# mLSTM phase: query/key and key/value chunks kept resident in SBUF and shared by both scan directions, with the block loops unrolled

A Trainium2 kernel in raw Bass, reviewed for correctness before it was run.

## The reference

~~~python
import jax
import jax.numpy as jnp
from jax import lax
import numpy as np
D_MODEL = 1024
BATCH = 1
SEQ = 256
DEPTH = 2
DEC_BATCH = 1
DEC_SEQ = 2048
PAST_LEN = 128
GRID_W = 64
HEAD_DIM = 64
NORM_EPS = 1e-6
MLSTM_HEADS = 4
MLSTM_W = MLSTM_HEADS * HEAD_DIM
MLSTM_CHUNK = 128
CONV_K = 3
FGATE_BIAS = 3.0
GQA_Q_HEADS = 6
GQA_KV_HEADS = 2
GQA_W = GQA_Q_HEADS * HEAD_DIM
GQA_KV_W = GQA_KV_HEADS * HEAD_DIM
AXIS_DIM = HEAD_DIM // 2
ROPE_THETA = 10000.0
Q_BLOCK = 128
DIL_PATTERNS = ((128, 1), (512, 4), (2048, 16))
DIL_HEADS_PER_GROUP = 2
DIL_HEADS = DIL_HEADS_PER_GROUP * len(DIL_PATTERNS)
DIL_W = DIL_HEADS * HEAD_DIM
MIX_W = MLSTM_W + GQA_W + DIL_W
IN_SPLITS = (MLSTM_W, MLSTM_W, MLSTM_W, MLSTM_W, 4 * MLSTM_HEADS, MLSTM_W,
             GQA_W, GQA_KV_W, GQA_KV_W, GQA_W,
             DIL_W, DIL_W, DIL_W, DIL_W)
IN_COLS = sum(IN_SPLITS)
kernel_name = 'hybrid_mlstm_gqa_dilated_encoder'
F32 = jnp.float32
def rms_norm(x, g):
    xf = x.astype(F32)
    y = xf * lax.rsqrt(jnp.mean(xf * xf, axis=-1, keepdims=True) + NORM_EPS)
    return (y * g.astype(F32)).astype(x.dtype)
def head_rms(a, g):
    return a * lax.rsqrt(jnp.mean(a * a, axis=-1, keepdims=True) + NORM_EPS) * g.astype(F32)
def to_heads(a, n):
    B, T, _ = a.shape
    return a.reshape(B, T, n, -1).transpose(0, 2, 1, 3)
def from_heads(a):
    B, H, T, D = a.shape
    return a.transpose(0, 2, 1, 3).reshape(B, T, H * D)
def centred_dwconv(x, w, b):
    K = w.shape[0]
    p = K // 2
    T = x.shape[1]
    xp = jnp.pad(x, ((0, 0), (p, p), (0, 0)))
    out = xp[:, 0:T] * w[0].astype(F32)
    for j in range(1, K):
        out = out + xp[:, j:j + T] * w[j].astype(F32)
    return out + b.astype(F32)
def axial_rope(T):
    rows = T // GRID_W
    r, c = jnp.meshgrid(jnp.arange(rows), jnp.arange(GRID_W), indexing='ij')
    r = r.reshape(-1).astype(F32)
    c = c.reshape(-1).astype(F32)
    inv = ROPE_THETA ** (-jnp.arange(0, AXIS_DIM, 2, dtype=F32) / AXIS_DIM)
    ang = jnp.concatenate([r[:, None] * inv, c[:, None] * inv], axis=-1)
    return jnp.cos(ang), jnp.sin(ang)
def apply_rope(x, cos, sin):
    half = HEAD_DIM // 2
    x1, x2 = x[..., :half], x[..., half:]
    return jnp.concatenate([x1 * cos - x2 * sin, x1 * sin + x2 * cos], axis=-1)
def alibi_slopes():
    return jnp.exp2(-8.0 * jnp.arange(1, DIL_HEADS + 1, dtype=F32) / DIL_HEADS)
def mlstm_scan(q, k, v, i_pre, f_pre):
    B, H, T, Dh = q.shape
    L = MLSTM_CHUNK
    nc = T // L
    log_f = jax.nn.log_sigmoid(f_pre)
    def chunks(a):
        return jnp.moveaxis(a.reshape(B, H, nc, L, *a.shape[3:]), 2, 0)
    causal = jnp.tril(jnp.ones((L, L), dtype=bool))
    def step(carry, xs):
        C, n, m = carry
        qc, kc, vc, ic, fc = xs
        bcum = jnp.cumsum(fc, axis=-1)
        b_tot = bcum[..., -1]
        d_intra = jnp.where(causal, bcum[..., :, None] - bcum[..., None, :] + ic[..., None, :], -jnp.inf)
        d_inter = bcum + m[..., None]
        m_row = jnp.maximum(d_inter, jnp.max(d_intra, axis=-1))
        w_intra = jnp.exp(d_intra - m_row[..., None]) * jnp.einsum('bhld,bhsd->bhls', qc, kc)
        w_inter = jnp.exp(d_inter - m_row)
        num = (w_inter[..., None] * jnp.einsum('bhld,bhde->bhle', qc, C)
               + jnp.einsum('bhls,bhse->bhle', w_intra, vc))
        den = w_inter * jnp.einsum('bhld,bhd->bhl', qc, n) + jnp.sum(w_intra, axis=-1)
        h = num / jnp.maximum(jnp.abs(den), jnp.exp(-m_row))[..., None]
        g = b_tot[..., None] - bcum + ic
        m_new = jnp.maximum(b_tot + m, jnp.max(g, axis=-1))
        decay = jnp.exp(b_tot + m - m_new)
        kw = jnp.exp(g - m_new[..., None])[..., None] * kc
        C_new = decay[..., None, None] * C + jnp.einsum('bhsd,bhse->bhde', kw, vc)
        n_new = decay[..., None] * n + jnp.sum(kw, axis=2)
        return (C_new, n_new, m_new), h
    init = (jnp.zeros((B, H, Dh, Dh), F32), jnp.zeros((B, H, Dh), F32), jnp.zeros((B, H), F32))
    xs = (chunks(q), chunks(k), chunks(v), chunks(i_pre), chunks(log_f))
    _, hs = lax.scan(step, init, xs)
    return jnp.moveaxis(hs, 0, 2).reshape(B, H, T, Dh)
def mlstm_mixer(q, k, v, o, gates, z, conv_w, conv_b, out_gain):
    qk = jax.nn.silu(centred_dwconv(jnp.concatenate([q, k], axis=-1), conv_w, conv_b))
    q, k = jnp.split(qk, 2, axis=-1)
    qh = to_heads(q, MLSTM_HEADS)
    kh = to_heads(k, MLSTM_HEADS) * HEAD_DIM ** -0.5
    vh = to_heads(v, MLSTM_HEADS)
    i_f, f_f, i_b, f_b = jnp.split(jnp.swapaxes(gates, 1, 2), 4, axis=1)
    h_fwd = mlstm_scan(qh, kh, vh, i_f, f_f)
    rev = lambda t: jnp.flip(t, axis=2)
    h_bwd = rev(mlstm_scan(rev(qh), rev(kh), rev(vh), rev(i_b), rev(f_b)))
    h = jax.nn.sigmoid(to_heads(o, MLSTM_HEADS)) * (h_fwd + h_bwd)
    hn = h * lax.rsqrt(jnp.mean(h * h, axis=-1, keepdims=True) + NORM_EPS)
    return from_heads(hn) * out_gain.astype(F32) * jax.nn.silu(z)
def gqa_mixer(q, k, v, z, q_norm, k_norm, cos, sin):
    B, T, _ = q.shape
    G = GQA_Q_HEADS // GQA_KV_HEADS
    qh = apply_rope(head_rms(to_heads(q, GQA_Q_HEADS), q_norm), cos, sin) * HEAD_DIM ** -0.5
    kh = apply_rope(head_rms(to_heads(k, GQA_KV_HEADS), k_norm), cos, sin)
    vh = to_heads(v, GQA_KV_HEADS)
    nb = T // Q_BLOCK
    qb = jnp.moveaxis(qh.reshape(B, GQA_KV_HEADS, G, nb, Q_BLOCK, HEAD_DIM), 3, 0)
    def attend(qblk):
        s = jnp.einsum('bkgqd,bksd->bkgqs', qblk, kh)
        p = jax.nn.softmax(s, axis=-1)
        return jnp.einsum('bkgqs,bksd->bkgqd', p, vh)
    ob = lax.map(attend, qb)
    o = jnp.moveaxis(ob, 0, 3).reshape(B, GQA_Q_HEADS, T, HEAD_DIM)
    return from_heads(o) * jax.nn.silu(z)
def dilated_branch(q, k, v, slopes, dilation, n_side):
    B, H, T, Dh = q.shape
    S = T // dilation
    nblk = -(-S // n_side)
    pad = nblk * n_side - S
    def gather_blocks(a):
        a = jnp.swapaxes(a.reshape(B, H, S, dilation, Dh), 2, 3)
        a = jnp.pad(a, ((0, 0), (0, 0), (0, 0), (0, pad), (0, 0)))
        return a.reshape(B, H, dilation, nblk, n_side, Dh)
    qb, kb, vb = gather_blocks(q), gather_blocks(k), gather_blocks(v)
    def band(a):
        ap = jnp.pad(a, ((0, 0), (0, 0), (0, 0), (1, 1), (0, 0), (0, 0)))
        return jnp.concatenate([ap[:, :, :, :-2], ap[:, :, :, 1:-1], ap[:, :, :, 2:]], axis=4)
    kw, vw = band(kb), band(vb)
    qi = jnp.arange(n_side)[:, None]
    kj = jnp.arange(3 * n_side)[None, :]
    rel = kj - n_side - qi
    key_pos = jnp.arange(nblk)[:, None, None] * n_side + (kj - n_side)[None]
    valid = (jnp.abs(rel) <= n_side)[None] & (key_pos >= 0) & (key_pos < S)
    bias = -slopes[:, None, None, None, None] * (jnp.abs(rel) * dilation).astype(F32)
    s = jnp.einsum('bhrnqd,bhrnkd->bhrnqk', qb, kw) * HEAD_DIM ** -0.5 + bias
    s = jnp.where(valid, s, -jnp.inf)
    lse = jax.nn.logsumexp(s, axis=-1)
    o = jnp.einsum('bhrnqk,bhrnkd->bhrnqd', jnp.exp(s - lse[..., None]), vw)
    def scatter_back(a, rest):
        a = a.reshape(B, H, dilation, nblk * n_side, *rest)[:, :, :, :S]
        return jnp.swapaxes(a, 2, 3).reshape(B, H, T, *rest)
    return scatter_back(o, (Dh,)), scatter_back(lse, ())
def dilated_mixer(q, k, v, z, slopes):
    qh, kh, vh = to_heads(q, DIL_HEADS), to_heads(k, DIL_HEADS), to_heads(v, DIL_HEADS)
    outs, lses = [], []
    for g, (window, dilation) in enumerate(DIL_PATTERNS):
        sl = slice(g * DIL_HEADS_PER_GROUP, (g + 1) * DIL_HEADS_PER_GROUP)
        o_g, l_g = dilated_branch(qh[:, sl], kh[:, sl], vh[:, sl], slopes[sl], dilation, window // (2 * dilation))
        outs.append(o_g)
        lses.append(l_g)
    alpha = jax.nn.softmax(jnp.stack(lses, axis=0), axis=0)
    o = jnp.concatenate([outs[g] * alpha[g][..., None] for g in range(len(DIL_PATTERNS))], axis=1)
    return from_heads(o) * jax.nn.silu(z)
def mixer_layer(h, w_in, gate_bias, conv_w, conv_b, out_gain, q_norm, k_norm, w_out, cos, sin, slopes):
    proj = jnp.matmul(h, w_in).astype(F32)
    cuts = [int(c) for c in np.cumsum(IN_SPLITS)[:-1]]
    (mq, mk, mv, mo, mg, mz, gq, gk, gv, gz, dq, dk, dv, dz) = jnp.split(proj, cuts, axis=-1)
    a = mlstm_mixer(mq, mk, mv, mo, mg + gate_bias.astype(F32), mz, conv_w, conv_b, out_gain)
    b = gqa_mixer(gq, gk, gv, gz, q_norm, k_norm, cos, sin)
    c = dilated_mixer(dq, dk, dv, dz, slopes)
    mixed = jnp.concatenate([a, b, c], axis=-1).astype(w_out.dtype)
    return jnp.matmul(mixed, w_out)
def trunk(x, norm_pre, w_in, mlstm_gate_bias, mlstm_conv_w, mlstm_conv_b, mlstm_out_gain,
          gqa_q_norm, gqa_k_norm, w_out, norm_post):
    T = x.shape[1]
    cos, sin = axial_rope(T)
    slopes = alibi_slopes()
    for l in range(DEPTH):
        h = rms_norm(x, norm_pre[l])
        y = mixer_layer(h, w_in[l], mlstm_gate_bias[l], mlstm_conv_w[l], mlstm_conv_b[l], mlstm_out_gain[l],
                        gqa_q_norm[l], gqa_k_norm[l], w_out[l], cos, sin, slopes)
        x = x + rms_norm(y, norm_post[l]).astype(x.dtype)
    return x
def setup_inputs(seed: int = 0) -> dict:
    key = jax.random.key(seed)
    ks = jax.random.split(key, 12)
    nrm = lambda k, s: jax.random.normal(k, s, dtype=F32)
    gate_mask = jnp.asarray(np.repeat(np.array([0.0, 1.0, 0.0, 1.0], np.float32), MLSTM_HEADS))
    return {
        'x_prompt': nrm(ks[0], (BATCH, SEQ, D_MODEL)),
        'x_sample': nrm(ks[1], (DEC_BATCH, DEC_SEQ, D_MODEL)),
        'norm_pre': 1.0 + 0.02 * nrm(ks[2], (DEPTH, D_MODEL)),
        'w_in': nrm(ks[3], (DEPTH, D_MODEL, IN_COLS)) * D_MODEL ** -0.5,
        'mlstm_gate_bias': FGATE_BIAS * gate_mask + 0.1 * nrm(ks[4], (DEPTH, 4 * MLSTM_HEADS)),
        'mlstm_conv_w': nrm(ks[5], (DEPTH, CONV_K, 2 * MLSTM_W)) * CONV_K ** -0.5,
        'mlstm_conv_b': 0.02 * nrm(ks[6], (DEPTH, 2 * MLSTM_W)),
        'mlstm_out_gain': 1.0 + 0.02 * nrm(ks[7], (DEPTH, MLSTM_W)),
        'gqa_q_norm': 1.0 + 0.02 * nrm(ks[8], (DEPTH, HEAD_DIM)),
        'gqa_k_norm': 1.0 + 0.02 * nrm(ks[9], (DEPTH, HEAD_DIM)),
        'w_out': nrm(ks[10], (DEPTH, MIX_W, D_MODEL)) * MIX_W ** -0.5,
        'norm_post': 1.0 + 0.02 * nrm(ks[11], (DEPTH, D_MODEL)),
    }
def reference(x_prompt, x_sample, norm_pre, w_in, mlstm_gate_bias, mlstm_conv_w, mlstm_conv_b,
              mlstm_out_gain, gqa_q_norm, gqa_k_norm, w_out, norm_post):
    y_prompt = trunk(x_prompt, norm_pre, w_in, mlstm_gate_bias, mlstm_conv_w, mlstm_conv_b,
                     mlstm_out_gain, gqa_q_norm, gqa_k_norm, w_out, norm_post)
    y_sample = trunk(x_sample, norm_pre, w_in, mlstm_gate_bias, mlstm_conv_w, mlstm_conv_b,
                     mlstm_out_gain, gqa_q_norm, gqa_k_norm, w_out, norm_post)
    return (y_prompt, y_sample)
_drawn_inputs = setup_inputs
def setup_inputs(seed=0):
    import zlib
    import numpy as np
    out = dict(_drawn_inputs(seed))
    spreads = {}
    factors = {'gqa_q_norm': 8.0, 'gqa_k_norm': 8.0}
    for name, (base, spread) in spreads.items():
        noise = np.random.default_rng([zlib.crc32(name.encode()), seed]).standard_normal(out[name].shape)
        drawn = base * np.exp(spread * noise) if base else spread * noise
        out[name] = jnp.asarray(drawn.astype(out[name].dtype))
    for name, factor in factors.items():
        out[name] = (out[name] * factor).astype(out[name].dtype)
    return out
~~~

## The kernel before

This version passed the check below.

Parts that the change does not touch are left out, as marked.

~~~python
from contextlib import ExitStack
import numpy as np
import concourse.bass as bass
from concourse import mybir
F32 = mybir.dt.float32
F32R = mybir.dt.float32r
ALU = mybir.AluOpType
ACT = mybir.ActivationFunctionType
AX = mybir.AxisListType
P = 128
D_MODEL = 1024
KT = D_MODEL // P
SEQ, DEC_SEQ = 256, 2048
TOK = SEQ + DEC_SEQ
NT = TOK // P
NTP = SEQ // P
DEPTH = 2
HD = 64
EPS = 1e-6
DMA = 16
CT_MQ, CT_MK, CT_MV = 0, 2, 4
CT_Z, CT_MO = 6, 14
CT_GQ, CT_GK, CT_GV = 16, 19, 20
CT_GATES = 21
CT_DILATED = 22
NCT = 31
CHUNK = 384
NCH = TOK // CHUNK
GQ_HEADS, KV_HEADS = 6, 2
GQ_PER_KV = GQ_HEADS // KV_HEADS
QC = 512
NQC = DEC_SEQ // QC
DIL = ((128, 1), (512, 4), (2048, 16))
NG = len(DIL)
SIDE = 64
PADTOK = SIDE + TOK + SIDE
MH = 4
GR = MH * NT
BIG = 1.0e30
# ... lines 40 to 47 left out
CREDITS = {
# ... lines 49 to 53 left out
STORES = {"project": ((NCT + 1) // 2 + 2, NCT // 2 + 1), "prepare": (8, 8),
          "gqa": (GQ_HEADS * NQC // 2,) * 2, "finish": (NT // 2, NT // 2)}
CONSTS = {"prepare": 6, "mlstm": 1, "finish": 2}
# ... lines 57 to 63 left out
class Kernel:
# ... lines 65 to 68 left out
    def sem(self, name):
        if name not in self.sems:
            self.sems[name] = self.ctx.enter_context(self.nc.semaphore(name))
        return self.sems[name]
    def dram(self, name, shape):
        self.a[name] = self.nc.dram_tensor(name, list(shape), F32).ap()
        return self.a[name]
def sbuf(k, ctx, name, shape, dtype=F32):
    return ctx.enter_context(k.nc.sbuf_tensor(f"{name}{k.layer}", list(shape), dtype))
def psum(k, ctx, name, shape):
    return ctx.enter_context(k.nc.psum_tensor(f"{name}{k.layer}", list(shape), F32))
# ... lines 80 to 87 left out
def pre_norm(k, L, h_hi, h_lo, ident, cols):
    nc = k.nc
    NU = 3
    NB = NT // NU
# ... lines 92 to 154 left out
KW = P + 2 * SIDE
# ... lines 156 to 164 left out
ORDER = [CT_DILATED + NG * kind + g for g in range(NG) for kind in range(3)] + list(range(CT_DILATED))
DL_FIRST = 26
WHALVES = 2 * KT
WEIGHTS = NCT + WHALVES
def weights_value(L, i):
    return (L * len(range(i % 2, WEIGHTS, 2)) + i // 2 + 1) * DMA
def project(k, L, h_hi, h_lo, zeros, ident):
    nc = k.nc
    phases = k.sem("phases_stored")
    NBLK = NG * NT
    NL = 3
    NSLOT = NCT * NCH
    with ExitStack() as ctx:
# ... lines 178 to 276 left out
        def _(pe):
# ... lines 278 to 296 left out
            def turn_values(j):
                past(pe, vc_ok, NBLK, j)
                for t in range(2):
                    mm = pe.transpose(ps_v[:, t, :], kv[j % NL][:, 1, t * P:(t + 1) * P], ident)
                mm.then_inc(vt_ok, 1)
            def turn(j):
                u = j % 2
                past(pe, p_ok, NBLK, j + 1)
                past(pe, pt_ok, NBLK, j - 1)
                for h in range(2):
                    for t in range(2):
                        mm = pe.transpose(ps_t[u][:, h * 2 + t, :], sb_[u][:, h, t * P:(t + 1) * P], ident)
                mm.then_inc(turned, 1)
            def weigh(j):
                u = j % 2
# ... lines 312 to 314 left out
                for h in range(2):
                    for t in range(2):
                        mm = pe.matmul(ps_o[:, h * HD:(h + 1) * HD], pt[:, h * 2 + t, :],
                                       v_t[u][:, t, h * HD:(h + 1) * HD], start=(t == 0), stop=(t == 1))
                mm.then_inc(pv_ok, 1)
            for s in range(NSLOT):
                chunk(s)
# ... lines 322 to 327 left out
                if weighed is not None:
                    weigh(weighed)
        def evict(engine, copy, s, sem):
            pos, c = divmod(s, NCH)
            u, lo, hi = pos % 2, c * CHUNK, (c + 1) * CHUNK
            if pos >= 2:
                engine.wait_ge(stored[u], stored_before(pos))
            past(engine, done, NSLOT, s + 1)
            if not dilation(pos):
# ... lines 337 to 389 left out
        def _(dve):
# ... lines 391 to 396 left out
            def bias(j):
# ... lines 398 to 406 left out
                past(dve, lse_ok, NBLK, j - 1)
                nc.vector.tensor_reduce(nmax[u][:], sb_[u][:], AX.X, ALU.max, negate=True).then_inc(nmax_ok, 1)
            def denominators(j):
                u = j % 2
# ... lines 411 to 416 left out
            def output(j):
# ... lines 418 to 421 left out
                nc.vector.tensor_tensor(out[u][:, :, 0:HD], ps_o[:, 0:2 * HD].rearrange("p (h e) -> p h e", e=HD),
                                        bc_free(den[u][:, 2:4], HD), ALU.mult).then_inc(out_ok, 1)
            split(0)
            for s in range(NSLOT):
# ... lines 426 to 437 left out
PIECES = ((0, SEQ + 2 * QC), (SEQ + 2 * QC, TOK))
TM = 5
def prepare(k, L, gate_cols, decay, ident, cols):
    nc = k.nc
    phases = k.sem("phases_stored")
    W = PIECES[0][1]
    NJ = 4
    SMOOTH = (2, 3, 0, 1)
    TURNS = ((4, "load", CT_GV), (2, "load", CT_MV), (0, "smoothed", 0), (3, "load", CT_MV + 1), (1, "smoothed", 1))
    GROUPS = -(-NT // 4)
    TRA, TRD = (TM * GROUPS + 1) // 2, TM * GROUPS // 2
    with ExitStack() as ctx:
# ... lines 450 to 484 left out
        NA, NV = 14, 32
        NA1, NV1, NV2, NV3 = 6, 14, 20, 32
        NIN = 6
# ... lines 488 to 491 left out
        def groups(i):
            return [(i * GROUPS + g, g * 4, min(4, NT - g * 4)) for g in range(GROUPS)]
        def copy_turned(engine, copy, parity, i):
            if i is None:
                return
            if i >= 2:
                engine.wait_ge(t_stored[i % 2], (L * ((TM + 1 - i % 2) // 2) + i // 2) * DMA)
            for g, tile, n in groups(i):
                if g % 2 == parity:
                    if g == (i + 1) * GROUPS - 1:
                        engine.wait_ge((tr_dve, tr_act)[parity], L * (TRD, TRA)[parity] + (g - 1) // 2 + 1)
                    engine.wait_ge(turned, L * TM * GROUPS + g + 1)
                    copy(t_out[i % 2][:, tile:tile + n, :], tr[g % 2][:, 0:n, :]).then_inc((tr_act, tr_dve)[parity], 1)
        def ends_of(t, d):
# ... lines 506 to 509 left out
        def _(sp):
# ... lines 511 to 528 left out
            def store_smooth(j):
                sp.wait_ge(smooth_ok, L * NJ + j + 1)
                if j < 2:
                    sp.dma_start(k.a["mqk"][4 + j], y[j % 2][:]).then_inc(y_stored[j % 2], DMA)
                else:
                    for e_ in range(2):
                        rows = slice(e_ * HD, (e_ + 1) * HD)
                        sp.dma_start(k.a["mqk"][(j - 2) * 2 + e_, rows], y[j % 2][rows, :]).then_inc(y_stored[j % 2], DMA)
            def store_turn(i):
                if i is not None:
# ... lines 539 to 543 left out
            def ends_to_heads():
# ... lines 545 to 548 left out
                for d in range(2):
                    sp.dma_start(m_in[d][:], k.a["gate_ends"][d].rearrange("(h c) x -> h c x", h=MH)).then_inc(hop, DMA)
            def stabilisers_to_chunks():
                sp.wait_ge(sv, L * NV + NV2)
                for d in range(2):
                    sp.dma_start(k.a["gate_m"][d].rearrange("(h c) -> h c", h=MH), m_out[d][:]).then_inc(hop, DMA)
                sp.wait_ge(hop, (L * 8 + 6) * DMA)
                for d in range(2):
# ... lines 557 to 568 left out
            load_smooth(0)
            sp.dma_start(par[:], k.a["conv_par"][at(L)].rearrange("a p c j -> p (a c) j")).then_inc(const_in, DMA)
            sp.dma_start(gain[:], k.a["gain_qk"][at(L)].rearrange("a p c -> p (a c)")).then_inc(const_in, DMA)
            for dst, src in ((sm_scale, "cv_scale"), (blk, "head_ones"), (rot, "rope_swap"), (scale, "rq_scale")):
                sp.dma_start(dst[:], k.a[src]).then_inc(const_in, DMA)
            sp.dma_start(bias[:], k.a["gate_bias"][at(L)].rearrange("a p c -> p (a c)")).then_inc(g_in, DMA)
            sp.dma_start(carries[:], k.a["carries"]).then_inc(g_in, DMA)
            for d in range(2):
# ... lines 577 to 602 left out
        def _(act):
# ... lines 604 to 651 left out
            def gate_weights():
# ... lines 653 to 659 left out
                assert st.n == NA
            act.wait_ge(const_in, consts_value(L, "prepare"))
            for j in range(NJ):
                square(j, 0)
# ... lines 664 to 681 left out
        def _(dve):
# ... lines 683 to 776 left out
            def gate_carries():
# ... lines 778 to 782 left out
                assert st.n == NV3, st.n
            dve.wait_ge(const_in, consts_value(L, "prepare"))
            nc.vector.tensor_tensor(gain[:], gain[:], scale[:], ALU.mult).then_inc(gain_ok, 1)
            dve.wait_ge(gain_ok, L + 1)
# ... lines 787 to 806 left out
        @block.gpsimd
        def _(pool):
            pool.wait_ge(table_in, (L + 1) * 2 * DMA)
            for j in range(NJ):
                for u, (a, z) in enumerate(PIECES):
                    pool.wait_ge(qn_ok, item(j, u) + 1)
                    if j:
                        pool.wait_ge(lo_ok, item(j - 1, u) + 1)
                    nc.gpsimd.tensor_tensor(t1[u][:], qn[u][:], cos[:, a:z], ALU.mult).then_inc(t1_ok, 1)
        @block.tensor
        def _(pe):
# ... lines 818 to 834 left out
            def turn(i):
# ... lines 836 to 845 left out
                for g, tile, n in groups(i):
                    if g >= 2:
                        pe.wait_ge((tr_act, tr_dve)[g % 2], L * (TRA, TRD)[g % 2] + g // 2)
                    for t in range(n):
                        mm = pe.transpose(tr[g % 2][:, t, :], tile_src[:, (tile + t) * P:(tile + t + 1) * P], ident)
                    mm.then_inc(turned, 1)
            pe.wait_ge(const_in, consts_value(L, "prepare"))
            for j in range(NJ):
                sum_squares(j, 0)
# ... lines 855 to 862 left out
            for d in range(2):
                for i, t in enumerate((a_, wi, em, kws)):
                    mm = pe.transpose(tr[d][:, i, 0:GR], t[d][:], ident[0:GR, 0:GR])
                mm.then_inc(g_turned, 1)
def attend_gqa(k, L, ident, cols, zeros, w_hi, w_lo):
    nc = k.nc
    phases = k.sem("phases_stored")
    NKT = DEC_SEQ // P
    LEAD = 4
    with ExitStack() as ctx:
# ... lines 873 to 900 left out
        SAMPLE = GQ_HEADS * NQC
        ITEMS = [(i // NQC, i % NQC, False) for i in range(SAMPLE)]
        for p in reversed(range(GQ_HEADS)):
            ITEMS.insert(4 * p + 2, (p, NQC, True))
        NI = len(ITEMS)
        TILES = [(o, kt) for o, (_, _, prompt) in enumerate(ITEMS) for kt in range(NTP if prompt else NKT)]
        NTILE = len(TILES)
        FIRST = [TILES.index((o, 0)) for o in range(NI)] + [NTILE]
        MAXES = [(o, n) for o, (_, _, prompt) in enumerate(ITEMS) for n in range(NTP if prompt else NKT)]
        NMAX = len(MAXES)
        HEADSTART = NKT + LEAD
        NFILL, NFILLQ, NFILLV = 5 * KV_HEADS, NQC + 4, NQC + 4 + KV_HEADS
        RPIECE = HD
# ... lines 914 to 922 left out
        def key_tile(f):
            o, kt = TILES[f]
            return kt if ITEMS[o][2] else NTP + kt
        def past(engine, sem, total, n):
            if n > 0:
                engine.wait_ge(sem, L * total + n)
        def by_dve(f):
            return f % 4 == 3
        def low_ready(engine, f):
            if by_dve(f):
                past(engine, plo_dve, NTILE // 4, f // 4 + 1)
            elif f >= 0:
                past(engine, plo_pool, NTILE - NTILE // 4, f - f // 4 + 1)
        SPLIT_AT = [24 * i + 3 for i in range(WHALVES)]
# ... lines 937 to 944 left out
        def _(sp):
# ... lines 946 to 970 left out
            for g in range(2):
                v_cols = slice(4 * P + g * HD, 4 * P + (g + 1) * HD)
                sp.dma_start(v[g][:], k.a["tokmaj"][:, v_cols].rearrange("(n p) d -> p n d", p=P)).then_inc(v_in, DMA)
            for o in range(2, NQC + 1):
                load(o)
# ... lines 976 to 993 left out
        def _(pe):
            pe.wait_ge(kv_in, (L + 1) * 4 * DMA)
            def max_product(m):
# ... lines 997 to 1004 left out
                pe.matmul(ps_x[m % 2][:, 0:w], q_hi2[c][:, q * P:(q + 1) * P], k_both[h // GQ_PER_KV][:, key0:key0 + w],
                          start=True, stop=True).then_inc(max_done, 1)
            def max_rows(o):
                past(pe, nmax_ok, NI, o + 1)
                for q in range(width(o) // P):
                    mm = pe.matmul(ps_m[0:2, q * P:(q + 1) * P], nmax[o % 2][:, q, :], ident_r[:], start=True, stop=True)
                mm.then_inc(row_done, 1)
            def scores(f):
                o, kt = TILES[f]
                h, c, _ = ITEMS[o]
# ... lines 1015 to 1017 left out
                if kt == 0:
                    past(pe, row_ok, NI, o + 1)
                pe.matmul(ps_s[f % 2][:, 0:w], k_one[g][:, tile], q_lom[c][:, 0:w], start=False, stop=True).then_inc(scored, 1)
            def weigh(f):
                o, kt = TILES[f]
# ... lines 1023 to 1033 left out
            pe.wait_ge(kone_in, (L + 1) * 2 * DMA)
            pe.wait_ge(fill, (L + 1) * NFILL)
            pe.wait_ge(fill_v, (L + 1) * NFILLV)
            max_rows(0)
# ... lines 1038 to 1048 left out
        def _(act):
            def exp_tile(f):
                w, r = width(TILES[f][0]), f % 4
                past(act, scored, NTILE, f + 1)
                past(act, pv_done, NTILE, f - 3)
                nc.scalar.activation(p_hi[r][:, 0:w], ps_s[f % 2][:, 0:w], ACT.Exp).then_inc(phi_ok, 1)
                low_ready(act, f - 2)
                nc.scalar.activation(prob[f % 2][:, 0:w], ps_s[f % 2][:, 0:w], ACT.Exp).then_inc(exped, 1)
            def row(o):
                c, w = ITEMS[o][1], width(o)
# ... lines 1059 to 1074 left out
            for f in range(NTILE):
# ... lines 1076 to 1078 left out
                if f in SPLIT_AT:
# ... lines 1080 to 1082 left out
                    nc.scalar.copy(w_hi[:, t, half], w_raw[(NCT + i) % 2][:]).then_inc(whi_ok, 1)
        def low_half(engine, vector, f, sem):
            w, r = width(TILES[f][0]), f % 4
            past(engine, exped, NTILE, f + 1)
# ... lines 1087 to 1089 left out
        @block.gpsimd
        def _(pool):
            for f in range(NTILE):
                if not by_dve(f):
# ... lines 1094 to 1101 left out
        def _(dve):
            def maximum(m):
# ... lines 1104 to 1109 left out
                if n == nq * nk - 1:
                    past(dve, max_read, NMAX, m + 1)
                    nc.vector.tensor_reduce(nmax[o % 2][:, 0:nq, 0], mx[o % 2][:, 0:nq, 0:nk], AX.X, ALU.max,
                                            negate=True).then_inc(nmax_ok, 1)
            def pieces(o):
                return width(o) // RPIECE
# ... lines 1116 to 1131 left out
                    since = f - FIRST[o + 1] - (6 if ITEMS[o][2] else 2)
                    if 0 <= since < pieces(o):
                        reciprocal(o, since)
                        if since == pieces(o) - 1:
                            output(o)
            for c in range(NQC + 1):
                nc.vector.memset(q_lom[c][HD:P, :].bitcast(F32), 0.0).then_inc(fill_v, 1)
            for u in range(2):
                nc.vector.memset(nmax[u][:].bitcast(F32), 0.0).then_inc(fill_v, 1)
            nc.vector.tensor_copy(ident_r[:], ident).then_inc(fill_v, 1)
            dve.wait_ge(fill_v, L * NFILLV + NFILLQ)
            for m in range(HEADSTART):
                maximum(m)
            for g in range(KV_HEADS):
                dve.wait_ge(fill, L * NFILL + 4 * KV_HEADS + g + 1)
                nc.vector.tensor_tensor(v_lo[g][:, :, 0:HD], v[g][:], v_hi[g][:, :, 0:HD].bitcast(F32), ALU.subtract).then_inc(fill_v, 1)
            for f in range(NTILE + 12):
                if 1 <= f <= NTILE and by_dve(f - 1):
                    low_half(dve, nc.vector, f - 1, plo_dve)
                for m in maxes_at(f):
                    maximum(m)
                finishing(f)
def mlstm(k, L, gate_cols, decay):
    nc = k.nc
    phases = k.sem("phases_stored")
    NU = 3
    NB = NT // NU
    with ExitStack() as ctx:
        def six(name, shape):
            return [[sbuf(k, ctx, f"ml_{name}{u}{d}", shape) for d in range(2)] for u in range(NU)]
        qk, kv, mb = six("qk", [P, 6, P]), six("kv", [P, 2 * MH, HD + 1]), six("mb", [P, MH, P])
        h_out, at_, kw = six("h", [P, MH, HD]), six("at", [P, MH, P]), six("kw", [P, MH, HD])
        arg, w, nd, den = (pair(k, ctx, "ml_" + x, s) for x, s in (
            ("arg", [P, MH, P]), ("w", [P, MH, P]), ("nd", [P, MH, HD + 1]), ("den", [P, MH])))
        state = pair(k, ctx, "ml_state", [P, 2, HD + 1])
        causal = sbuf(k, ctx, "ml_causal", [P, 2, P])
        ps_s = [psum(k, ctx, f"ml_ps_s{d}", [P, MH, P]) for d in range(2)]
        ps_i = [psum(k, ctx, f"ml_ps_i{d}", [P, 512]) for d in range(2)]
        ps_n = [psum(k, ctx, f"ml_ps_n{d}", [P, 512]) for d in range(2)]
        ps_c = [psum(k, ctx, f"ml_ps_c{d}", [P, 512]) for d in range(2)]
        loaded = [[k.sem(f"ml_loaded{u}{d}") for d in range(2)] for u in range(NU)]
        stored = [[k.sem(f"ml_stored{u}{d}") for d in range(2)] for u in range(NU)]
        const_in = k.sem("consts_in")
        fill, arg_ok, w_ok, s_ok, at_ok, kw_ok, mm_ok, chain, h_ok, state_ok, nd_ok = (
            k.sem("ml_" + s) for s in ("fill", "arg_ok", "w_ok", "s_ok", "at_ok", "kw_ok", "mm_ok", "chain",
                                       "h_ok", "state_ok", "nd_ok"))
        block = ctx.enter_context(nc.Block())
        W = HD + 1
        NFILL = 2 + 2 * NU
        NLOAD = 3
        def chunk(b, u, d):
            return b * NU + u if d == 0 else b * -NU + (NT - 1 - u)
        def number(b, u, d):
            return (L * NB + b) * (2 * NU) + u * 2 + d
        def gate(which, d, c):
            t = gate_cols[:, d * 4 + which, :].rearrange("p (h c) -> p h c", c=NT)
            return t[:, :, at(c)].rearrange("p h x -> p (h x)")
        def heads(ps):
            return ps[:, 0:MH * W].rearrange("p (h e) -> p h e", e=W)
        def slots(engine, early, late):
            early(0, 0)
            with engine.Fori(0, NB - 1) as b:
                for u in range(NU):
                    early(b + (u + 1) // NU, (u + 1) % NU)
                    late(b, u)
            for u in range(NU):
                if u + 1 < NU:
                    early(NB - 1, u + 1)
                late(NB - 1, u)
        @block.sync
        def _(sp):
            sp.dma_start(causal[:], k.a["causal"]).then_inc(const_in, DMA)
            def loads(b, u):
                for d in range(2):
                    c = chunk(b, u, d)
                    sp.wait_ge(mm_ok, number(b, u, d) + 1)
                    tok, s = at(c * P, P), loaded[u][d]
                    sp.dma_start(qk[u][d][:], k.a["mqk"][:, :, tok].rearrange("c p t -> p c t")).then_inc(s, DMA)
                    M = k.a["gate_M"][d].rearrange("(h c) l -> c h l", c=NT)[at(c)].rearrange("c h l -> (c h) l")
                    sp.dma_start(mb[u][d][:], M.partition_broadcast(P)).then_inc(s, DMA)
                    sp.dma_start(kv[u][d][:, :, 0:HD],
                                 k.a["tokmaj"][tok, 0:2 * MH * HD].rearrange("t (h e) -> t h e", e=HD)).then_inc(s, DMA)
            def stores(b, u):
                for d in range(2):
                    sp.wait_ge(h_ok, number(b, u, d) + 1)
                    sp.dma_start(rows_of(k.a["mh"][d], chunk(b, u, d) * P, P, 0, MH * HD),
                                 h_out[u][d][:].rearrange("p h e -> p (h e)")).then_inc(stored[u][d], DMA)
            for u in range(NU):
                loads(0, u)
            with sp.Fori(0, NB - 1) as b:
                for u in range(NU):
                    loads(b + 1, u)
                    stores(b, u)
            for u in range(NU):
                stores(NB - 1, u)
            for u in range(NU):
                for d in range(2):
                    sp.wait_ge(stored[u][d], (L + 1) * NB * DMA + DMA)
            sp.sem_inc(phases, 1)
        @block.gpsimd
        def _(pool):
            with pool.Fori(0, NB) as b:
                pool.wait_ge(const_in, consts_value(L, "mlstm"))
                for u in range(NU):
                    for d in range(2):
                        m = number(b, u, d)
                        pool.wait_ge(loaded[u][d], (L * NB + b + 1) * NLOAD * DMA)
                        pool.wait_ge(w_ok, m + 1)
                        mask = causal[:, d, :].unsqueeze(1).to_broadcast([P, MH, P])
                        nc.gpsimd.tensor_tensor(arg[d][:], mask, mb[u][d][:], ALU.subtract).then_inc(arg_ok, 1)
                        pool.wait_ge(mm_ok, m + 1)
                        nc.gpsimd.tensor_tensor(kw[u][d][:], kv[u][d][:, 0:MH, 0:HD], bc_free(gate(3, d, chunk(b, u, d)), HD),
                                                ALU.mult).then_inc(kw_ok, 1)
        @block.scalar
        def _(act):
            with act.Fori(0, NB) as b:
                for u in range(NU):
                    for d in range(2):
                        m = number(b, u, d)
                        act.wait_ge(arg_ok, m + 1)
                        act.wait_ge(at_ok, m + 1)
                        a = gate_cols[:, d * 4, :]
                        for h in range(MH):
                            ins = nc.scalar.activation(w[d][:, h, :], arg[d][:, h, :], ACT.Exp,
                                                       bias=a[:, at(chunk(b, u, d) + h * NT)])
                        ins.then_inc(w_ok, 1)
        @block.vector
        def _(dve):
            for d in range(2):
                nc.vector.memset(state[d][:], 0.0).then_inc(fill, 1)
                for u in range(NU):
                    nc.vector.memset(kv[u][d][:, MH:, HD:W], 1.0).then_inc(fill, 1)
            dve.wait_ge(fill, (L + 1) * NFILL)
            def weigh_scores(b, u):
                for d in range(2):
                    m = number(b, u, d)
                    dve.wait_ge(w_ok, m + 1 + 2)
                    dve.wait_ge(s_ok, m + 1)
                    dve.wait_ge(mm_ok, m + 1)
                    nc.vector.tensor_tensor(at_[u][d][:], w[d][:], ps_s[d][:], ALU.mult).then_inc(at_ok, 1)
            def outputs(b, u):
                for d in range(2):
                    m, c = number(b, u, d), chunk(b, u, d)
                    st = Steps(dve, chain, m * 4)
                    dve.wait_ge(mm_ok, m + 1 + 2 * NU)
                    st.mark(nc.vector.tensor_tensor(nd[d][:], heads(ps_i[d]), bc_free(gate(1, d, c), W), ALU.mult))
                    for pr in range(2):
                        for e in range(2):
                            rows = slice(e * HD, (e + 1) * HD)
                            ins = nc.vector.scalar_tensor_tensor(
                                out=state[d][rows, pr, :], in0=state[d][rows, pr, :], scalar=decay[rows, d, pr, at(c)],
                                in1=heads(ps_c[d])[rows, pr * 2 + e, :], op0=ALU.mult, op1=ALU.add)
                    ins.then_inc(state_ok, 1)
                    st.join()
                    nc.vector.tensor_tensor(nd[d][:], nd[d][:], heads(ps_n[d]), ALU.add).then_inc(nd_ok, 1)
                    dve.wait_ge(nd_ok, m + 1 + 2)
                    dcol = nd[d][:, :, HD:W].rearrange("p h x -> p (h x)")
                    st.mark(nc.vector.scalar_tensor_tensor(out=den[d][:], in0=dcol, scalar=-1.0, in1=dcol,
                                                           op0=ALU.mult, op1=ALU.max))
                    st.join()
                    st.mark(nc.vector.tensor_tensor(den[d][:], den[d][:], gate(2, d, c), ALU.max))
                    st.join()
                    st.mark(nc.vector.reciprocal(den[d][:], den[d][:]))
                    st.join()
                    dve.wait_ge(stored[u][d], (L * NB + b) * DMA + DMA)
                    nc.vector.tensor_tensor(h_out[u][d][:], nd[d][:, :, 0:HD], bc_free(den[d][:], HD),
                                            ALU.mult).then_inc(h_ok, 1)
            slots(dve, weigh_scores, outputs)
        @block.tensor
        def _(pe):
            pe.wait_ge(fill, (L + 1) * NFILL)
            def scores(b, u):
                for d in range(2):
                    m = number(b, u, d)
                    pe.wait_ge(loaded[u][d], (L * NB + b + 1) * NLOAD * DMA)
                    pe.wait_ge(at_ok, m + 1)
                    for pr in range(2):
                        mm = pe.matmul(ps_s[d][:, pr * 2:pr * 2 + 2, :], qk[u][d][:, 4 + pr, :], qk[u][d][:, pr * 2:pr * 2 + 2, :],
                                       start=True, stop=True)
                    mm.then_inc(s_ok, 1)
            def products(b, u):
                for d in range(2):
                    m = number(b, u, d)
                    pe.wait_ge(state_ok, m + 1)
                    for h in range(MH):
                        pe.matmul(ps_i[d][:, h * W:(h + 1) * W], qk[u][d][:, h, :], state[d][:, h // 2, :],
                                  start=True, stop=True)
                    pe.wait_ge(kw_ok, m + 1)
                    for pr in range(2):
                        both = slice(pr * 2, pr * 2 + 2)
                        pe.matmul(ps_c[d][:, pr * 2 * W:(pr + 1) * 2 * W], kw[u][d][:, both, :].rearrange("p e f -> p (e f)"),
                                  kv[u][d][:, MH + pr * 2:MH + pr * 2 + 2, :].rearrange("p e f -> p (e f)"), start=True, stop=True)
                    pe.wait_ge(at_ok, m + 1 + 2)
                    pe.wait_ge(nd_ok, m + 1)
                    for h in range(MH):
                        mm = pe.matmul(ps_n[d][:, h * W:(h + 1) * W], at_[u][d][:, h, :], kv[u][d][:, MH + h, :], start=True, stop=True)
                    mm.then_inc(mm_ok, 1)
            slots(pe, scores, products)
NZ = 8
def finish(k, L, ident, cols, w_hi, w_lo):
    nc = k.nc
    phases = k.sem("phases_stored")
    with ExitStack() as ctx:
        gpost = sbuf(k, ctx, "fi_gpost", [P, D_MODEL])
        mgain = sbuf(k, ctx, "fi_mgain", [P, 2])
        x = pair(k, ctx, "fi_x", [P, D_MODEL])
        z = pair(k, ctx, "fi_z", [P, NZ + 2, P])
        e = sbuf(k, ctx, "fi_e", [P, NZ + 2, P])
        gq = pair(k, ctx, "fi_gq", [P, 3, P])
        hm = pair(k, ctx, "fi_hm", [P, 2, MH, HD])
        dl = pair(k, ctx, "fi_dl", [P, NG, 2, HD + 1])
        od = sbuf(k, ctx, "fi_od", [P, NG, 2, HD])
        eo = sbuf(k, ctx, "fi_eo", [P, MH, HD])
        hsq = sbuf(k, ctx, "fi_hsq", [P, MH, HD])
        hst = sbuf(k, ctx, "fi_hst", [P, 3, MH])
        al = sbuf(k, ctx, "fi_al", [P, 2, 2, NG])
        am = sbuf(k, ctx, "fi_am", [P, 2, 2])
        m_hi = pair(k, ctx, "fi_mhi", [P, KT, P], F32R)
        m_lo = pair(k, ctx, "fi_mlo", [P, KT, P], F32R)
        mix = sbuf(k, ctx, "fi_mix", [P, KT, P])
        y = sbuf(k, ctx, "fi_y", [P, D_MODEL])
        xo = pair(k, ctx, "fi_xo", [P, D_MODEL])
        yst = sbuf(k, ctx, "fi_yst", [P, 4])
        ps_y = [psum(k, ctx, f"fi_ps_y{u}", [P, D_MODEL]) for u in range(2)]
        ps_o = psum(k, ctx, "fi_ps_o", [P, 512])
        ps_h = psum(k, ctx, "fi_ps_h", [P, 4, P])
        ps_d = psum(k, ctx, "fi_ps_d", [P, 4, P])
        const_in = k.sem("consts_in")
# ... lines 1360 to 1369 left out
        NB = NT // 2
        NLOAD = 3 + NG
        NCHAIN = 9
# ... lines 1373 to 1376 left out
        def exists(b, c):
            return not isinstance(b, int) or 0 <= c < NT
        def slots(engine, slot):
            for c in range(-2, 1):
                slot(0, c)
# ... lines 1382 to 1387 left out
        def _(sp):
            def loads(b, c, prompt):
# ... lines 1390 to 1392 left out
                s, tok = loaded[u], at(n * P, P)
                sp.dma_start(z[u][:], k.a["proj"][CT_Z:CT_Z + NZ + 2, :, tok].rearrange("c p t -> p c t")).then_inc(s, DMA)
                sp.dma_start(hm[u][:].rearrange("p d h e -> p d (h e)"), k.a["mh"][:, tok, :].rearrange("d t e -> t d e")).then_inc(s, DMA)
                sp.dma_start(gq[u][:], k.a["gqo"].rearrange("(c h) d t -> (h d) c t", h=2)[:, :, tok]).then_inc(s, DMA)
                for g, (_, dil) in enumerate(DIL):
                    s0, s1 = (0, SEQ) if prompt else (SEQ, TOK)
                    seq = k.a["dil_out"][g][s0:s1, :].rearrange("(r j) e -> j r e", r=dil)
                    j0 = (n * (P // dil)) if prompt else (n - NTP) * (P // dil)
                    sp.dma_start(dl[u][:, g].rearrange("p h e -> p (h e)"), seq[at(j0, P // dil)]).then_inc(s, DMA)
            def load_x(b, c):
                sp.dma_start(x[c % 2][:], rows_of(k.a["x"], (b * 2 + c) * P, P, 0, D_MODEL)).then_inc(x_in[c % 2], DMA)
# ... lines 1404 to 1413 left out
            loads(0, 1, True)
            sp.dma_start(gpost[:], k.a["gain_post"][at(L), :].partition_broadcast(P)).then_inc(const_in, DMA)
            sp.dma_start(mgain[:], k.a["gain_mlstm"][at(L)].rearrange("a p c -> p (a c)")).then_inc(const_in, DMA)
            load_x(0, 0)
            load_x(0, 1)
            slots(sp, slot)
            for u in range(2):
                sp.wait_ge(stored[u], stored_value(L, "finish", u, NB))
            sp.sem_inc(phases, 1)
        @block.gpsimd
        def _(pool):
            def gate(b, c):
                u, m = c % 2, number(b, c)
                pool.wait_ge(loaded[u], (uses(b, c) + 1) * NLOAD * DMA)
                nc.gpsimd.tensor_tensor(hm[u][:, 0], hm[u][:, 0], hm[u][:, 1], ALU.add).then_inc(hs_ok, 1)
                pool.wait_ge(sig_ok, m + 1)
                nc.gpsimd.tensor_tensor(z[u][:, 0:NZ], z[u][:, 0:NZ], e[:, 0:NZ], ALU.mult).then_inc(z_ok, 1)
            def mix_gq(b, c):
                u, m = c % 2, number(b, c)
                pool.wait_ge(z_ok, m + 2)
                pool.wait_ge(lo_ok, m + 1)
                nc.gpsimd.tensor_tensor(mix[:, 2:5, :], gq[u][:], z[u][:, 2:5, :], ALU.mult).then_inc(gqz_ok, 1)
            def residual(b, c):
                u, m = c % 2, number(b, c)
                pool.wait_ge(yn_ok, m + 1)
                pool.wait_ge(x_in[u], (uses(b, c) + 1) * DMA)
                pool.wait_ge(stored[u], stored_value(L, "finish", u, b + c // 2))
                nc.gpsimd.tensor_tensor(xo[u][:], x[u][:], y[:], ALU.add).then_inc(x_ok, 1)
            def slot(b, c):
                if exists(b, c + 1):
# ... lines 1444 to 1450 left out
        def _(act):
            def log_part(b, c):
                u, m = c % 2, number(b, c)
                st = Steps(act, sig_chain, m * 2)
                act.wait_ge(loaded[u], (uses(b, c) + 1) * NLOAD * DMA)
                act.wait_ge(z_ok, m + 1)
                act.wait_ge(o_ok, m + 1)
# ... lines 1458 to 1498 left out
        def _(dve):
            dve.wait_ge(const_in, consts_value(L, "finish"))
            def normalise(b, c):
                u, m = c % 2, number(b, c)
# ... lines 1503 to 1510 left out
                st.mark(nc.vector.tensor_tensor(hsq[:], eo[:], eo[:], ALU.mult))
                nc.vector.tensor_tensor(al[:, 0], lse, bc_free(am[:, 0, :], NG), ALU.subtract).then_inc(lse_ok, 1)
                st.join()
                nc.vector.tensor_reduce(hst[:, 0, :], hsq[:], AX.X, ALU.add).then_inc(hss_ok, 1)
# ... lines 1515 to 1524 left out
                dve.wait_ge(hrs_ok, m + 1)
                nc.vector.tensor_tensor(hm[u][:, 0], eo[:], bc_free(hst[:, 2, :], HD), ALU.mult).then_inc(hn_ok, 1)
                return st
            def gate_mixed(b, c, st):
# ... lines 1529 to 1560 left out
        def _(pe):
            def turn_o(b, c):
                pe.wait_ge(sig_ok, number(b, c) + 1)
                for j in range(2):
                    mm = pe.transpose(ps_o[:, j * P:(j + 1) * P], e[:, NZ + j, :], ident)
                mm.then_inc(o_ok, 1)
            def turn_heads(b, c):
                pe.wait_ge(hn_ok, number(b, c) + 1)
# ... lines 1569 to 1571 left out
                for g in range(NG):
                    mm = pe.transpose(ps_d[:, g, :], od[:, g].rearrange("p h e -> p (h e)"), ident)
                mm.then_inc(turned, 1)
            def multiply(b, c, half):
                u, cols_ = c % 2, slice(half * 512, (half + 1) * 512)
# ... lines 1577 to 1592 left out
def constants():
# ... lines 1594 to 1601 left out
    c["cos"] = np.ascontiguousarray(np.tile(np.cos(ang).T, (4, 1)).astype(np.float32))
    c["sin"] = np.ascontiguousarray(np.tile(np.sin(ang).T, (4, 1)).astype(np.float32))
# ... lines 1604 to 1610 left out
    c["rq_scale"] = np.tile(np.array([s[0], s[0], s[0], 1.0], np.float32), (P, 1))
    c["cv_scale"] = np.tile(np.array([1.0, 1.0, s[0], s[0]], np.float32), (P, 1))
# ... lines 1613 to 1688 left out
def laid_out(inputs):
    f = {n: np.ascontiguousarray(np.asarray(v)) for n, v in inputs.items()}
    D = f["w_in"].shape[0]
# ... lines 1692 to 1700 left out
    qk = np.stack([np.tile(f["gqa_q_norm"], (1, 2))] * 3 + [np.tile(f["gqa_k_norm"], (1, 2))], axis=-1)
# ... lines 1702 to 1712 left out
def kernel(**inputs):
# ... lines 1714 to 1717 left out
    arrays = {n: nc.dram_tensor(f"in_{n}", list(v.shape), F32, kind="ExternalInput").ap() for n, v in data.items()}
    arrays["y"] = nc.dram_tensor("y", [TOK, D_MODEL], F32, kind="ExternalOutput").ap()
# ... lines 1720 to 1723 left out
~~~

## The change

The forward and backward mLSTM scans visit the same 18 chunks in opposite orders, so each chunk's `mqk` and `tokmaj` data used to be loaded twice. This version gives every chunk its own place in SBUF and loads it once, in the first nine slots. The second half of the walk reads what the other direction brought in, and only the per-direction `gate_M` rows are still streamed. The hardware loops become Python loops so that chunk indices and semaphore values are known at build time.

~~~diff
--- before.py
+++ after.py
@@ -1158,9 +1158,11 @@
     NB = NT // NU
     with ExitStack() as ctx:
         def six(name, shape):
             return [[sbuf(k, ctx, f"ml_{name}{u}{d}", shape) for d in range(2)] for u in range(NU)]
-        qk, kv, mb = six("qk", [P, 6, P]), six("kv", [P, 2 * MH, HD + 1]), six("mb", [P, MH, P])
+        qk = [sbuf(k, ctx, f"ml_qk{c}", [P, 6, P]) for c in range(NT)]
+        kv = sbuf(k, ctx, "ml_kv", [P, NT, 2 * MH, HD + 1])
+        mb = six("mb", [P, MH, P])
         h_out, at_, kw = six("h", [P, MH, HD]), six("at", [P, MH, P]), six("kw", [P, MH, HD])
         arg, w, nd, den = (pair(k, ctx, "ml_" + x, s) for x, s in (
             ("arg", [P, MH, P]), ("w", [P, MH, P]), ("nd", [P, MH, HD + 1]), ("den", [P, MH])))
         state = pair(k, ctx, "ml_state", [P, 2, HD + 1])
@@ -1176,50 +1178,51 @@
             k.sem("ml_" + s) for s in ("fill", "arg_ok", "w_ok", "s_ok", "at_ok", "kw_ok", "mm_ok", "chain",
                                        "h_ok", "state_ok", "nd_ok"))
         block = ctx.enter_context(nc.Block())
         W = HD + 1
-        NFILL = 2 + 2 * NU
-        NLOAD = 3
+        NFILL = 3
+        NLOAD = 3 * (NT // 2) // NU + (NT // 2) // NU
         def chunk(b, u, d):
-            return b * NU + u if d == 0 else b * -NU + (NT - 1 - u)
+            return b * NU + u if d == 0 else NT - 1 - (b * NU + u)
+        def loaded_value(b):
+            n = b + 1
+            return (L * NLOAD + n + 2 * min(n, NT // 2 // NU)) * DMA
         def number(b, u, d):
             return (L * NB + b) * (2 * NU) + u * 2 + d
         def gate(which, d, c):
             t = gate_cols[:, d * 4 + which, :].rearrange("p (h c) -> p h c", c=NT)
             return t[:, :, at(c)].rearrange("p h x -> p (h x)")
         def heads(ps):
             return ps[:, 0:MH * W].rearrange("p (h e) -> p h e", e=W)
-        def slots(engine, early, late):
+        def slots(early, late):
             early(0, 0)
-            with engine.Fori(0, NB - 1) as b:
+            for b in range(NB):
                 for u in range(NU):
-                    early(b + (u + 1) // NU, (u + 1) % NU)
+                    if (b, u) != (NB - 1, NU - 1):
+                        early(b + (u + 1) // NU, (u + 1) % NU)
                     late(b, u)
-            for u in range(NU):
-                if u + 1 < NU:
-                    early(NB - 1, u + 1)
-                late(NB - 1, u)
         @block.sync
         def _(sp):
             sp.dma_start(causal[:], k.a["causal"]).then_inc(const_in, DMA)
             def loads(b, u):
                 for d in range(2):
-                    c = chunk(b, u, d)
+                    c, s = chunk(b, u, d), loaded[u][d]
+                    tok = at(c * P, P)
                     sp.wait_ge(mm_ok, number(b, u, d) + 1)
-                    tok, s = at(c * P, P), loaded[u][d]
-                    sp.dma_start(qk[u][d][:], k.a["mqk"][:, :, tok].rearrange("c p t -> p c t")).then_inc(s, DMA)
+                    if b * NU + u < NT // 2:
+                        sp.dma_start(qk[c][:], k.a["mqk"][:, :, tok].rearrange("c p t -> p c t")).then_inc(s, DMA)
+                        sp.dma_start(kv[:, c, :, 0:HD],
+                                     k.a["tokmaj"][tok, 0:2 * MH * HD].rearrange("t (h e) -> t h e", e=HD)).then_inc(s, DMA)
                     M = k.a["gate_M"][d].rearrange("(h c) l -> c h l", c=NT)[at(c)].rearrange("c h l -> (c h) l")
                     sp.dma_start(mb[u][d][:], M.partition_broadcast(P)).then_inc(s, DMA)
-                    sp.dma_start(kv[u][d][:, :, 0:HD],
-                                 k.a["tokmaj"][tok, 0:2 * MH * HD].rearrange("t (h e) -> t h e", e=HD)).then_inc(s, DMA)
             def stores(b, u):
                 for d in range(2):
                     sp.wait_ge(h_ok, number(b, u, d) + 1)
                     sp.dma_start(rows_of(k.a["mh"][d], chunk(b, u, d) * P, P, 0, MH * HD),
                                  h_out[u][d][:].rearrange("p h e -> p (h e)")).then_inc(stored[u][d], DMA)
             for u in range(NU):
                 loads(0, u)
-            with sp.Fori(0, NB - 1) as b:
+            for b in range(NB - 1):
                 for u in range(NU):
                     loads(b + 1, u)
                     stores(b, u)
             for u in range(NU):
@@ -1229,23 +1232,23 @@
                     sp.wait_ge(stored[u][d], (L + 1) * NB * DMA + DMA)
             sp.sem_inc(phases, 1)
         @block.gpsimd
         def _(pool):
-            with pool.Fori(0, NB) as b:
-                pool.wait_ge(const_in, consts_value(L, "mlstm"))
+            pool.wait_ge(const_in, consts_value(L, "mlstm"))
+            for b in range(NB):
                 for u in range(NU):
                     for d in range(2):
                         m = number(b, u, d)
-                        pool.wait_ge(loaded[u][d], (L * NB + b + 1) * NLOAD * DMA)
+                        pool.wait_ge(loaded[u][d], loaded_value(b))
                         pool.wait_ge(w_ok, m + 1)
                         mask = causal[:, d, :].unsqueeze(1).to_broadcast([P, MH, P])
                         nc.gpsimd.tensor_tensor(arg[d][:], mask, mb[u][d][:], ALU.subtract).then_inc(arg_ok, 1)
                         pool.wait_ge(mm_ok, m + 1)
-                        nc.gpsimd.tensor_tensor(kw[u][d][:], kv[u][d][:, 0:MH, 0:HD], bc_free(gate(3, d, chunk(b, u, d)), HD),
+                        nc.gpsimd.tensor_tensor(kw[u][d][:], kv[:, chunk(b, u, d), 0:MH, 0:HD], bc_free(gate(3, d, chunk(b, u, d)), HD),
                                                 ALU.mult).then_inc(kw_ok, 1)
         @block.scalar
         def _(act):
-            with act.Fori(0, NB) as b:
+            for b in range(NB):
                 for u in range(NU):
                     for d in range(2):
                         m = number(b, u, d)
                         act.wait_ge(arg_ok, m + 1)
@@ -1258,10 +1261,9 @@
         @block.vector
         def _(dve):
             for d in range(2):
                 nc.vector.memset(state[d][:], 0.0).then_inc(fill, 1)
-                for u in range(NU):
-                    nc.vector.memset(kv[u][d][:, MH:, HD:W], 1.0).then_inc(fill, 1)
+            nc.vector.memset(kv[:, :, MH:, HD:W], 1.0).then_inc(fill, 1)
             dve.wait_ge(fill, (L + 1) * NFILL)
             def weigh_scores(b, u):
                 for d in range(2):
                     m = number(b, u, d)
@@ -1295,39 +1297,40 @@
                     st.join()
                     dve.wait_ge(stored[u][d], (L * NB + b) * DMA + DMA)
                     nc.vector.tensor_tensor(h_out[u][d][:], nd[d][:, :, 0:HD], bc_free(den[d][:], HD),
                                             ALU.mult).then_inc(h_ok, 1)
-            slots(dve, weigh_scores, outputs)
+            slots(weigh_scores, outputs)
         @block.tensor
         def _(pe):
             pe.wait_ge(fill, (L + 1) * NFILL)
             def scores(b, u):
                 for d in range(2):
                     m = number(b, u, d)
-                    pe.wait_ge(loaded[u][d], (L * NB + b + 1) * NLOAD * DMA)
+                    pe.wait_ge(loaded[u][d], loaded_value(b))
                     pe.wait_ge(at_ok, m + 1)
                     for pr in range(2):
-                        mm = pe.matmul(ps_s[d][:, pr * 2:pr * 2 + 2, :], qk[u][d][:, 4 + pr, :], qk[u][d][:, pr * 2:pr * 2 + 2, :],
+                        mm = pe.matmul(ps_s[d][:, pr * 2:pr * 2 + 2, :], qk[chunk(b, u, d)][:, 4 + pr, :], qk[chunk(b, u, d)][:, pr * 2:pr * 2 + 2, :],
                                        start=True, stop=True)
                     mm.then_inc(s_ok, 1)
             def products(b, u):
                 for d in range(2):
                     m = number(b, u, d)
                     pe.wait_ge(state_ok, m + 1)
                     for h in range(MH):
-                        pe.matmul(ps_i[d][:, h * W:(h + 1) * W], qk[u][d][:, h, :], state[d][:, h // 2, :],
+                        pe.matmul(ps_i[d][:, h * W:(h + 1) * W], qk[chunk(b, u, d)][:, h, :], state[d][:, h // 2, :],
                                   start=True, stop=True)
                     pe.wait_ge(kw_ok, m + 1)
                     for pr in range(2):
                         both = slice(pr * 2, pr * 2 + 2)
                         pe.matmul(ps_c[d][:, pr * 2 * W:(pr + 1) * 2 * W], kw[u][d][:, both, :].rearrange("p e f -> p (e f)"),
-                                  kv[u][d][:, MH + pr * 2:MH + pr * 2 + 2, :].rearrange("p e f -> p (e f)"), start=True, stop=True)
+                                  kv[:, chunk(b, u, d), MH + pr * 2:MH + pr * 2 + 2, :].rearrange("p e f -> p (e f)"),
+                                  start=True, stop=True)
                     pe.wait_ge(at_ok, m + 1 + 2)
                     pe.wait_ge(nd_ok, m + 1)
                     for h in range(MH):
-                        mm = pe.matmul(ps_n[d][:, h * W:(h + 1) * W], at_[u][d][:, h, :], kv[u][d][:, MH + h, :], start=True, stop=True)
+                        mm = pe.matmul(ps_n[d][:, h * W:(h + 1) * W], at_[u][d][:, h, :], kv[:, chunk(b, u, d), MH + h, :], start=True, stop=True)
                     mm.then_inc(mm_ok, 1)
-            slots(pe, scores, products)
+            slots(scores, products)
 NZ = 8
 def finish(k, L, ident, cols, w_hi, w_lo):
     nc = k.nc
     phases = k.sem("phases_stored")
~~~

## The check

The check is the build for the chip, then a run in the instruction-level simulator with its race detector on. The run must end, and the outputs must be finite and agree with the reference within bounds. The ways it can end:

A. it passes
B. a data race: two accesses to the same memory (SBUF, PSUM or DRAM) that nothing orders, a PSUM bank conflict among them
C. a semaphore race: a wait that different increments can meet, or an increment or clear that is not ordered with a wait and can change what the wait sees
D. deadlock or hang: instructions wait on each other for ever, whether the build finds the cycle, the simulator stops, or the run times out
E. NaN or inf turns up in an output or on the way
F. wrong values: finite, but they differ from the reference by more than the check allows
G. a read of memory that was never written or still holds another tile's data, or an access out of bounds
H. the build refuses the kernel: no space, an operand or instruction that the hardware rules do not allow, or a check of the builder such as low-precision accumulation
I. the chip stops the program with an error

## The review, before the run

Constants: NT = 18, NU = 3, NB = 6, and the slot number is s = 3b + u.

**Coverage of the resident chunks.** Loads run under `if b * NU + u < NT // 2`, so for s = 0..8. Direction 0 brings chunks 0..8 and direction 1 brings 17..9, so each chunk is written exactly once per layer. The new `chunk` equals the old one for both directions.

**Cross-direction reads.** From s = 9, direction 0 reads chunk s, which direction 1 loaded at slot 17-s. The tightest case is chunk 9. It is loaded at (b=2, u=2, d=1) on `loaded[2][1]` and read at (b=3, u=0, d=0), where the explicit wait is on `loaded[0][0]`. PE executed `scores(2, 2)` earlier in its own stream and waited there on `loaded[2][1]` for `loaded_value(2)`. Pool did the same one slot earlier. Chunk 8, read by d=1 at slot 9, is covered the same way by `loaded[2][0]`. Only PE and Pool read `qk` and `kv`.

**Load counts.** Each (u, d) gets three DMAs for b = 0..2 and one for b = 3..5, so 12 per layer. `NLOAD` is 27//3 + 9//3 = 12. `loaded_value` gives 3, 6, 9, 10, 11, 12 (times DMA), matching the cumulative counts. Layer 1 starts from 12.

**Increments running ahead.** `loads(b+1, u)` waits `mm_ok` at `number + 1`. The waits elsewhere imply a credit of 2*NU, so this means `products(b, u, d)` has finished. That product needed PE's `loaded` wait and Pool's, the latter through `kw_ok`. No later DMA on that semaphore can satisfy an earlier wait.

**`mb`, `kw`, `at_`, `h_out`.** They keep their six buffers and old guards. `mb` is refilled only after `mm_ok`, which follows Pool's read through `arg_ok`, `w_ok` and `at_ok`.

**Ones columns.** One memset covers `kv[:, :, MH:, HD:W]`. Three increments now occur (two states, one `kv`), and `NFILL = 3`. PE waits for them before any matmul. The memset overlaps the first DMAs in time, but those write columns 0:HD and the memset writes column HD. The earlier version had the same unordered, byte-disjoint pair.

**Unrolled order.** `slots` emits early(0,0), then early of the next slot and late of the current one, skipping only the early after (5,2). This is the former order. SP's prologue, body and tail are also unchanged. Moving Pool's `const_in` wait ahead of the loop still orders it before the first read of `causal`. Integer `b` already reached `at`, `gate`, `rows_of` and `decay` in the old prologues and tails.

**Shapes and names.** `kv[:, c, MH+2pr:MH+2pr+2, :]` is contiguous, so its rearrange to 130 columns holds. Names `ml_qk{c}` plus the layer suffix do not collide. PSUM use and arithmetic are unchanged.

**SBUF space: the least certain point.** Bytes per partition:
- `qk` 18 × 3072 = 55296; `kv` 18 × 2080 = 37440.
- `mb` 12288, `at_` 12288, `h_out` 6144, `kw` 6144.
- `arg` and `w` 8192, `nd` 2080, `state` 1040, `causal` 1024, `den` 32.

The sum is 141968, against about 80 KB before. If `w_hi` and `w_lo` (32768 each) stay allocated from the attention phase to `finish`, the total is 207504. `gate_cols` (2304), `decay` (288) and `ident` (512) raise it to 210608. The Trainium skill's SBUF page leaves about 208 KiB, or 212992 bytes, after the DMA scratch. About 2.3 KB then remains for `zeros`, `cols` and alignment, whose sizes are in omitted lines. `project` already holds 147456 bytes of `h_hi`/`h_lo` beside its own buffers, so these constants are probably small. It appears to fit, narrowly if the output weights are live. No other suspicion stays open.

Chances: A 0.70, B 0.04, C 0.02, D 0.02, E 0.01, F 0.02, G 0.02, H 0.16, I 0.01.

Forecast: A

## The result

The version passed the check. It also gave the right result on a Trainium2 chip.

## An earlier try

An earlier version of this change failed with a semaphore race:

~~~text
SemaphoreRace: SP (I-18673) increments semaphore 220:ml_loaded00 from 48 to 64 and is not ordered after Pool (I-18840)'s wait for it >= 48, which can be met by SP (I-18649) (incremented it to 16), SP (I-18650) (incremented it to 32), SP (I-18652) (incremented it to 48) and also by SP (I-18650) (incremented it to 32), SP (I-18652) (incremented it to 48) and this update: on hardware the wait may pass after either.
~~~

From that version to this one:

~~~diff
--- before.py
+++ after.py
@@ -1201,23 +1201,23 @@
                         early(b + (u + 1) // NU, (u + 1) % NU)
                     late(b, u)
         @block.sync
         def _(sp):
             sp.dma_start(causal[:], k.a["causal"]).then_inc(const_in, DMA)
             def loads(b, u):
                 for d in range(2):
                     c, s = chunk(b, u, d), loaded[u][d]
                     tok = at(c * P, P)
+                    sp.wait_ge(mm_ok, number(b, u, d) + 1)
                     if b * NU + u < NT // 2:
                         sp.dma_start(qk[c][:], k.a["mqk"][:, :, tok].rearrange("c p t -> p c t")).then_inc(s, DMA)
                         sp.dma_start(kv[:, c, :, 0:HD],
                                      k.a["tokmaj"][tok, 0:2 * MH * HD].rearrange("t (h e) -> t h e", e=HD)).then_inc(s, DMA)
-                    sp.wait_ge(mm_ok, number(b, u, d) + 1)
                     M = k.a["gate_M"][d].rearrange("(h c) l -> c h l", c=NT)[at(c)].rearrange("c h l -> (c h) l")
                     sp.dma_start(mb[u][d][:], M.partition_broadcast(P)).then_inc(s, DMA)
             def stores(b, u):
                 for d in range(2):
                     sp.wait_ge(h_ok, number(b, u, d) + 1)
                     sp.dma_start(rows_of(k.a["mh"][d], chunk(b, u, d) * P, P, 0, MH * HD),
                                  h_out[u][d][:].rearrange("p h e -> p (h e)")).then_inc(stored[u][d], DMA)
             for u in range(NU):
                 loads(0, u)
~~~

## Which parts matter

Each of these was run through the same check:

- the change without its part at lines 1191 to 1221 (from `def slots(engine, early, late):`) of the kernel before: was refused by the build ("AssertionError: in_.size() = 98304, out.size() = 768 in_.shape = (128, 6, 128), out.shape = (6, 128) /   line 1692, in encoder: mlstm(k, L, gate_cols, decay) /   line 1206, in mlstm: @block.sync")
- the change without its part at lines 1233 to 1238 (from `with pool.Fori(0, NB) as b:`) of the kernel before: deadlocked ("DeadlockException: Deadlock detected! / simulate(): machine quiescent with 13 timeline(s) still parked — deadlock: /   core 0 I-18674: parked on SemWait { wait: SyncWait { sync_type: semaphore, id: 105, ant_name: Some("ml_mm_ok"), wait_mode: sem_ge_imm, wait_value: Some(7), wait_reg: None }, receive_overhead_ns: 0 }")

## Why

**One semaphore, several DMAs: this place decided.** Each `loaded[u][d]` counts the `qk`, `kv` and `mb` DMAs of trips b = 0..2 and the `mb` DMA of each later trip. In the earlier try the two resident DMAs stood above `sp.wait_ge(mm_ok, number(b, u, d) + 1)`, and only the `mb` DMA stood below it.

In the first nine slots a call of `loads` then emits four SP instructions per direction: `qk`, `kv`, wait, `mb`. The report puts the first three increments of `ml_loaded00` at I-18649, I-18650 and I-18652, which leaves I-18651 for the wait. The six (u, d) pairs of the first block take 24 instructions, so I-18673 is the `qk` DMA of `loads(1, 0)`, d = 0. Nothing before it held SP until the first trip had been consumed.

That DMA raises the semaphore from 48 to 64. If the first trip's `qk` DMA is late, its share of the 48 can be filled by the next trip's. Pool's wait for 48 then passes while one of the first trip's transfers is unfinished. The report names exactly this pair of sets.

No buffer needed the wait there, because `qk[c]` and `kv[:, c]` are written once per layer. The semaphore needed it. With the wait first, trip b+1 cannot add to `loaded[u][d]` until `mm_ok` reaches `number(b, u, d) + 7`. That is the same value DVE takes as the end of that product, in `dve.wait_ge(mm_ok, m + 1 + 2 * NU)`.

The product follows PE's own `loaded` wait in `scores`. It also follows Pool's, because `products` has `pe.wait_ge(kw_ok, m + 1)`, and Pool raises `kw_ok` only after waiting on `loaded`. Both waiters are therefore past 48 before the count can reach 64.

**Counts.** Trips b = 0..2 add three DMAs and b = 3..5 add one. `loaded_value` gives 3, 6, 9, 10, 11, 12 times 16, and `NLOAD` is 12.

The run that kept Pool's old loop shows how tight this is. Its wait was `(L * NB + b + 1) * NLOAD * DMA`, which is 192 on the first trip. In code order, Pool stops there before raising any `arg_ok` or `kw_ok`. SP has issued `loads(0, 0..2)`, which brings `loaded[0][0]` to 48, and next waits for `mm_ok` at 7 in `loads(1, 0)`. Without `arg_ok`, ACT raises no `w_ok`, DVE stops in `weigh_scores(0, 0)`, and PE stops in `scores(0, 1)` at its wait for `at_ok`, before `products(0, 0)`; this takes the credits of two that the waits imply for `w_ok` and `at_ok`. So Pool waits for SP's loads, SP for PE's product, and PE, through DVE and ACT, for Pool.

The printed entry waits for `mm_ok` at 7. It names no engine. SP's `loads(1, 0)` waits for that value; DVE's `outputs(0, 0)` would too, but in code order DVE stops before it.

**Chunks loaded by the other direction.** From slot 9 on, each direction reads chunks that the other one loaded. Direction 0 reads chunk 9 at (3, 0), while direction 1 loaded it at (2, 2) on `loaded[2][1]`. The wait at the read is on `loaded[0][0]`, which is not the semaphore that load raised. PE's `scores(2, 2)` and Pool's trip (2, 2) cover that load, since each waited for `loaded[2][1]` earlier in its own stream. A new reader on an engine without those earlier waits would need cover of its own, by a wait or by a chain of waits through PE or Pool (not run).

**Matching parts.** Keeping the old `slots` to `loads` region was refused by the build. The old `qk[u][d][:]` indexes into one of the new per-chunk tensors and yields a 6 by 128 destination for a 128 by 6 by 128 source. This shows that the layouts belong together and says nothing about ordering.

**Space and ones columns.** The build found room, which the printed code alone does not prove. The single `kv` memset and `NFILL = 3` agree: two states and one fill.

**Not settled.** No run shows how close SBUF is to full. No run removed the cross-direction cover or changed the nine-slot split, which here divides evenly by NU = 3.

## On a chip

The version gave the right result on a Trainium2 chip; the earlier try is not shown to have run there. The Trainium skill's page on DMA bandwidth and descriptors says that a DMA's up to 16 engines finish independently and that two DMAs in flight on one semaphore can fill each other's count. One good chip run would therefore not have cleared the earlier order, whereas the race detector reported the missing order itself.

## The review in hindsight

The review was right, and the deciding step is the paragraph "Increments running ahead". It followed `mm_ok` back through `kw_ok` to both waiters and concluded: "No later DMA on that semaphore can satisfy an earlier wait." That is the fault of the earlier try, closed by the line that moved.

The cross-direction paragraph was also sound. It noticed that the explicit wait at chunk 9 is on a different semaphore, and it found the earlier wait in the same engine's stream.

The review closed the semaphore by the order of the lines but did not say how fragile that order is. It never remarked that the `mm_ok` wait protects no `qk` or `kv` bytes and is there, for those DMAs, only for the count. That remark would have told a reader which line must not be moved.

The 0.16 on H was fair: part of the allocation is in lines left out, and only the build settled it.

## What to carry to other kernels

When a streamed buffer becomes resident, the wait that guarded its reuse may still be guarding the semaphore its loads increment. When the number of loads per trip changes partway through a loop, recount every wait on that semaphore in every engine; one wait left on the old formula deadlocked here. Where a consumer waits on a different semaphore from the one the load raised, find the wait that does cover that load, such as an earlier one in that same engine's stream.
